# A change to a kernel

A Trainium2 kernel in Tile. Each change is traced through the code before it is run; then its result is given, and at the end why.

## The inputs

From the reference program:

~~~python
D_MODEL = 1024
BATCH = 1
SEQ = 1024
DEPTH = 1
DEC_BATCH = 8
DEC_SEQ = 4
PAST_LEN = 8192
PAGE_SIZE = 128
RET_HEADS = 4
RET_DK = D_MODEL // 8
RET_DV = 2 * RET_DK
RET_QK = RET_HEADS * RET_DK
RET_V = RET_HEADS * RET_DV
RET_CHUNK = 128
ROPE_BASE = 10000.0
SG_GROUPS = 4
SG_GW = D_MODEL // 8
SG_W = SG_GROUPS * SG_GW
SG_CHUNK = 128
X_HEADS = 4
X_DH = D_MODEL // 8
X_W = X_HEADS * X_DH
MEM_LEN = 256
N_BRANCH = 3
D_FF = 2816
CONV_W = 3
EPS = 1e-6
IN_WIDTHS = (RET_QK, RET_QK, RET_V, RET_V, SG_W, SG_W, X_W, N_BRANCH * D_MODEL)
IN_COLS = sum(IN_WIDTHS)
kernel_name = "retention_sgu_memxattn_convffn_step"
F32 = jnp.float32
_first_inputs = setup_inputs
_narrow_inputs = setup_inputs
~~~

The reference program's inputs, by name, type and shape:

~~~text
x_prompt: float32 [1, 1024, 1024]
x_sample: float32 [8, 4, 1024]
mem_prompt: float32 [1, 256, 1024]
state_ret: float32 [1, 8, 4, 128, 256]
state_conv: float32 [1, 8, 2, 5632]
cache_mem_k: float32 [1, 8, 256, 4, 128]
cache_mem_v: float32 [1, 8, 256, 4, 128]
norm_mix_g: float32 [1, 1024]
w_in: float32 [1, 1024, 7680]
b_gate: float32 [1, 3072]
ret_gn_g: float32 [1, 4, 256]
sg_ln_g: float32 [1, 512]
sg_ws: float32 [1, 4, 128, 128]
sg_bs: float32 [1, 4, 128]
mem_norm_g: float32 [1, 1024]
w_mem_kv: float32 [1, 1024, 1024]
w_br_ret: float32 [1, 1024, 1024]
w_br_sg: float32 [1, 512, 1024]
w_br_x: float32 [1, 512, 1024]
w_o: float32 [1, 1024, 1024]
norm_ffn_g: float32 [1, 1024]
w_up: float32 [1, 1024, 5632]
conv_w: float32 [1, 3, 5632]
conv_b: float32 [1, 5632]
w_down: float32 [1, 2816, 1024]
norm_final_g: float32 [1024]
~~~

## The kernel

This version passes the check below. Parts that the changes do not touch are left out, as marked.

~~~python
from collections import deque
from contextlib import ExitStack
import concourse.bass as bass
import concourse.tile as tile
from concourse import mybir
from concourse._compat import with_exitstack
F32 = mybir.dt.float32
F32R = mybir.dt.float32r
AF = mybir.ActivationFunctionType
ALU = mybir.AluOpType
AX = mybir.AxisListType
P = 128
D = 1024
TP = 1024
NSAMP = 32
T = TP + NSAMP
CH = ((0, 384), (384, 384), (768, 288))
H = 4
DK = 128
DV = 256
MEM = 256
NUP = 44
NFF = 22
EPS = 1e-6
NSLOT = 40
# ... lines 26 to 39 stand in the diff
    o += [("gc", 0), ("gc", 1)]
    o += [("bs", j) for j in range(4)]
    for m in range(8):
        if m < 6:
            o += [("gc", m + 2)]
        if m % 2 == 0:
            o += [("bx", m // 2)]
    o += [("ga", m) for m in range(8)]
    o += [("br", m) for m in range(8)]
    o += [("wo", m) for m in range(8)]
# ... lines 50 to 60 left out
SLABS = slab_order()
@with_exitstack
def step_kernel(ctx: ExitStack, tc: tile.TileContext, xT, memT, wslab, cst, ident_d, rope, vec, sgc, sgm, sgs,
                sret, kc, vc, hist, yT, sretp, cstate, ckT, cv, srets, sgv):
    nc = tc.nc
    cp = ctx.enter_context(tc.tile_pool(name="cp", bufs=1))
    wp = ctx.enter_context(tc.tile_pool(name="wp", bufs=1))
    sp = ctx.enter_context(tc.tile_pool(name="sp", bufs=1))
    app = ctx.enter_context(tc.tile_pool(name="app", bufs=2, space=bass.MemoryType.PSUM))
    pctx = ctx.enter_context(ExitStack())
    mpp = pctx.enter_context(tc.tile_pool(name="mpp", bufs=2, space=bass.MemoryType.PSUM))
    dp = ctx.enter_context(tc.tile_pool(name="dp", bufs=1, space=bass.MemoryType.DRAM))
    def slot(name, dt=F32, shape=None):
        return sp.tile(shape or [P, T], dt, tag="S", name=name, bufs=NSLOT)
    def small(name, shape, bufs=2):
        return cp.tile(shape, F32, tag=name, name=name, bufs=bufs)
    def mp():
        return mpp.tile([P, 3, 512], F32, tag="mp", name="mp")
    def ap():
        return app.tile([P, 512], F32, tag="ap", name="ap")
    def dma(out, in_):
        nc.sync.dma_start(out=out, in_=in_)
    def mm(out, l, r, start=True, stop=True):
        nc.tensor.matmul(out=out, lhsT=l, rhs=r, start=start, stop=stop)
    def act(out, in_, func=AF.Identity, scale=1.0, bias=0.0, **kw):
        nc.scalar.activation(out=out, in_=in_, func=func, scale=scale, bias=bias, **kw)
    def vtt(out, a, b, op):
        nc.vector.tensor_tensor(out=out, in0=a, in1=b, op=op)
    def ptt(out, a, b, op):
        nc.gpsimd.tensor_tensor(out=out, in0=a, in1=b, op=op)
    def stt(out, a, s, b, op0, op1):
        nc.vector.scalar_tensor_tensor(out=out, in0=a, scalar=s, in1=b, op0=op0, op1=op1)
    def f(t):
        return t.bitcast(F32)
# ... lines 95 to 98 left out
    raws, hil, wst = {}, {}, {"d": 0, "p": 0, "live": 0}
    def w_dma():
        i = wst["d"]
        if i < len(SLABS) and i - wst["p"] < 2:
            t = wp.tile([P, 1024], F32, tag="wr", name="wr", bufs=2)
            dma(t, wslab[i])
            raws[i] = t
            wst["d"] += 1
    def w_prep():
        i = wst["p"]
# ... lines 109 to 132 stand in the diff
    def step():
        while gens:
            try:
                next(gens[0])
                return True
            except StopIteration:
                gens.popleft()
        return False
    wait = []
    def later(n, fn):
        wait.append([n, fn])
    def hook(w=1.0):
        for e in wait:
            e[0] -= 1
        while wait and wait[0][0] <= 0:
            wait.pop(0)[1]()
        rate[1] += rate[0] * w
        while rate[1] >= 1.0:
            rate[1] -= 1.0
            step()
    def drain():
        while step():
            pass
    def fm(key, ops, kbase=0, free=True, corder=False):
        hi, lo = w_get(key)
        hv = hi.rearrange("p (k c) -> p k c", c=P)
        lv = lo.rearrange("p (k c) -> p k c", c=P)
        ps = mp()
        n = len(ops)
        if corder:
            w_ahead()
            for c, (c0, w) in enumerate(CH):
                for k in range(n):
                    rh, rl = ops[k]
                    for i, (a, r) in enumerate(((hv, rh), (hv, rl), (lv, rh))):
                        mm(ps[:, c, 0:w], a[:, kbase + k, :], r[:, c0:c0 + w],
                           start=(k == 0 and i == 0), stop=(k == n - 1 and i == 2))
                    hook(1.0 / 3)
        else:
            for k in range(n):
                rh, rl = ops[k]
                for i, (a, r) in enumerate(((hv, rh), (hv, rl), (lv, rh))):
                    for c, (c0, w) in enumerate(CH):
                        mm(ps[:, c, 0:w], a[:, kbase + k, :], r[:, c0:c0 + w],
                           start=(k == 0 and i == 0), stop=(k == n - 1 and i == 2))
                if k == 0 or k == 3:
                    w_ahead()
                hook()
        if free:
            w_free(key)
        return ps
    def tm(keys, ops, evac):
        ws = [w_get(k) for k in keys]
        wv = [(a.rearrange("p (k c) -> p k c", c=256), b.rearrange("p (k c) -> p k c", c=256)) for a, b in ws]
        for t in range(9):
            if t % 3 == 0:
                ps = mp()
            M = P if t < 8 else NSAMP
            o = ps[0:M, t % 3, 0:256]
            for k in range(8):
                wh, wl = wv[k // 4]
                ah, al = ops[k]
                sl = slice(t * P, t * P + M)
                mm(o, ah[:, sl], wh[:, k % 4, :], start=(k == 0), stop=False)
                mm(o, ah[:, sl], wl[:, k % 4, :], start=False, stop=False)
                mm(o, al[:, sl], wh[:, k % 4, :], start=False, stop=(k == 7))
                if k == 3 and t < 8:
                    hook()
            if t % 3 == 2:
                for j in range(3):
                    u = t - 2 + j
                    evac(u, ps[0:P if u < 8 else NSAMP, j, 0:256])
            if t == 1:
                w_ahead()
            if t < 8:
# ... lines 208 to 260 stand in the diff
            dma(xr[k], xT[k])
        cosT = slot("cosT")
        sinT = slot("sinT")
        cB = slot("cB")
        dma(ident, ident_d)
# ... lines 266 to 302 stand in the diff
            sw = slot("sw")
            out = slot(name)
            for (a, b) in ((0, 64), (64, 0)):
                for o, i in zip(seg(sw), psv(ps)):
                    nc.scalar.copy(out=o[a:a + 64], in_=i[b:b + 64])
            for o, i, c in zip(seg(out), psv(ps), seg(cosT)):
                vtt(o, i, c, ALU.mult)
            ptt(sw, sw, sinT, ALU.mult)
            vtt(out, out, sw, ALU.add)
            return out
        def silu_evac(ps):
            th = slot("th")
            out = slot("silu")
            scaled(out, ps)
            act(th, out, AF.Tanh, scale=0.5)
            stt(out, th, 1.0, out, ALU.add, ALU.mult)
# ... lines 319 to 327 stand in the diff
            s0 = [slot("s0", shape=[P, 4, DV]) for _ in range(2)]
            for i in range(2):
                dma(s0[i], sret[h, :, 4 * i:4 * i + 4, :])
            qs = qt[:, TP:T]
            ks = kt[:, TP:T]
# ... lines 333 to 338 stand in the diff
                nc.vector.bn_stats(out=bs[0:M], in_=src)
# ... lines 340 to 346 stand in the diff
                rt = slot("rt")
                rts[p] = rt
                for i in range(2):
                    sl = slice((2 * p + i) * P, (2 * p + i + 1) * P)
                    mm(a[:, i * P:(i + 1) * P], kt[:, sl], qt[:, sl])
                for i in range(2):
                    sl = slice((2 * p + i) * P, (2 * p + i + 1) * P)
                    nc.tensor.transpose(a[:, 256 + i * P:256 + (i + 1) * P], kt[:, sl], ident)
                vtt(rt[:, 0:256].rearrange("p (a b) -> p a b", a=2), a[:, 0:256].rearrange("p (a b) -> p a b", a=2),
                    cB[:, CDM + h * P:CDM + (h + 1) * P].unsqueeze(1).to_broadcast([P, 2, P]), ALU.mult)
                act(rt[:, 256:512], a[:, 256:512], scale=cB[:, CKD + h:CKD + h + 1])
            def B(n):
# ... lines 359 to 371 left out
                S[0] = new
                norm_rows(a[:, 256:512], rt[:, 512 + i * DV:512 + (i + 1) * DV], P, cB[:, CEQ + h:CEQ + h + 1])
            def C(p):
                rt = rts.pop(p)
                a = ap()
                for e in range(2):
                    for i in range(2):
                        nc.tensor.transpose(a[:, e * 256 + i * P:e * 256 + (i + 1) * P],
                                            rt[:, 512 + i * DV + e * P:512 + i * DV + (e + 1) * P], ident)
                for e in range(2):
                    stt(ot[e][:, p * 256:(p + 1) * 256], a[:, e * 256:(e + 1) * 256],
                        vecs[:, VGN + 2 * h + e:VGN + 2 * h + e + 1], silu[e][:, p * 256:(p + 1) * 256],
# ... lines 384 to 402 stand in the diff
                    norm_rows(sc[0][0:32, 0:256], st[0:32, 512:768], 32, cB[0:32, CES + h:CES + h + 1])
# ... lines 404 to 410 stand in the diff
                if i % 2:
                    later(2, lambda: dma(srets[h, :, 4 * (i // 2):4 * (i // 2) + 4, :], t))
            def SD():
                a = ap()
                for e in range(2):
                    nc.tensor.transpose(a[:, e * 32:e * 32 + 32], st[0:32, 512 + e * P:512 + (e + 1) * P],
                                        ident[0:32, 0:32])
                for e in range(2):
                    stt(ot[e][:, TP:T], a[:, e * 32:e * 32 + 32],
                        vecs[:, VGN + 2 * h + e:VGN + 2 * h + e + 1], silu[e][:, TP:T], ALU.mult, ALU.mult)
# ... lines 421 to 429 left out
        mops = []
        mss = []
        scr = [dp.tile([P, T], F32, name=f"scr{i}") for i in range(16)]
        scx = [dp.tile([P, T], F32, name=f"scx{i}") for i in range(8)]
        def memprep():
# ... lines 435 to 441 left out
            for i in range(2):
                hi = slot("mh", F32R, [P, 4, MEM])
                lo = slot("ml", F32R, [P, 4, MEM])
                for k in range(4):
                    g = vecs[:, VMN + 4 * i + k:VMN + 4 * i + k + 1]
                    act(hi[:, k, :], mraw[i][:, k, :], scale=g)
                    stt(lo[:, k, :], mraw[i][:, k, :], g, f(hi[:, k, :]), ALU.mult, ALU.subtract)
                    mops.append((hi[:, k, :], lo[:, k, :]))
                    yield
                sq = slot("msq", shape=[P, 4, MEM])
                ptt(sq, mraw[i], mraw[i], ALU.mult)
                yield
                vtt(sq[:, 0:2, :], sq[:, 0:2, :], sq[:, 2:4, :], ALU.add)
                o = s[:, i * MEM:(i + 1) * MEM]
                vtt(o, sq[:, 0, :], sq[:, 1, :], ALU.add)
                if i:
                    vtt(s[:, 0:MEM], s[:, 0:MEM], o, ALU.add)
# ... lines 459 to 543 stand in the diff
        sgS = slot("sgS")
        dma(sgC[:, 0:640], sgc[:, 0:640])
        dma(sgW[:, 0:1024], sgc[:, 640:1664])
        dma(sgS[:, 0:160], sgm)
        dma(sgS[0:32, 256:384], sgs)
        vt = lambda t: vg[t // 2][:, t % 2, :] if t < 8 else sgS[0:32, 512:1024]
        def sg_setup():
            vtt(sgW[:, 0:512].rearrange("p (a b) -> p a b", a=4), sgW[:, 0:512].rearrange("p (a b) -> p a b", a=4),
                sgS[:, 0:128].unsqueeze(1).to_broadcast([P, 4, P]), ALU.mult)
            vtt(sgS[0:32, 256:384].rearrange("p (a b) -> p a b", a=4),
                sgS[0:32, 256:384].rearrange("p (a b) -> p a b", a=4),
                sgS[0:32, 128:160].unsqueeze(1).to_broadcast([32, 4, 32]), ALU.mult)
# ... lines 556 to 558 left out
        def ln_row(t):
            M = P if t < 8 else 32
# ... lines 561 to 596 left out
        def kc_load(h):
            if h < H:
                kcl[h] = [slot("kc", shape=[P, 4, MEM]) for _ in range(2)]
                for i in range(2):
                    dma(kcl[h][i], kc[h, :, 4 * i:4 * i + 4, :])
        def vc_load(h):
            if h < H:
                vcl[h] = [slot("vc", shape=[P, 4, 2, P]) for _ in range(2)]
                for i in range(2):
                    dma(vcl[h][i], vc[h, :, 4 * i:4 * i + 4])
        def xattn(h):
            KT, VM = ktv
            q = xq[h]
            kcs = kcl.pop(h)
            vcs = vcl.pop(h)
            ox = slot("ox")
# ... lines 613 to 619 stand in the diff
                sm = small("xsm", [P, 2])
                rc = small("xrc", [P, 2])
                nc.vector.tensor_reduce(out=mx[0:M, 0:n], in_=src, axis=AX.X, op=ALU.max, negate=True)
                for i in range(n):
                    act(dst[:, i, :], src[:, i, :], AF.Exp, bias=mx[0:M, i:i + 1], accum_out=sm[0:M, i:i + 1])
                nc.vector.reciprocal(out=rc[0:M, 0:n], in_=sm[0:M, 0:n])
                for i in range(n):
                    nc.vector.tensor_scalar(out=dst[:, i, :], in0=dst[:, i, :], scalar1=rc[0:M, i:i + 1],
                                            scalar2=None, op0=ALU.mult)
# ... lines 629 to 686 left out
        def reload(idx, dst):
            raw = {}
# ... lines 689 to 697 left out
        scale = float(DK) ** -0.5
        def sv_unit(fh):
            def sv_evac(t, o):
                act(vt(t)[:, fh * 256:(fh + 1) * 256], o, AF.Gelu_apprx_tanh,
                    scale=rtok[0:P if t < 8 else NSAMP, t:t + 1])
# ... lines 703 to 711 left out
        rate[0] = 1.0
# ... lines 713 to 738 left out
        drain()
        rate[0] = 0.5
# ... lines 741 to 743 left out
        drain()
        rate[0] = 0.0
# ... lines 746 to 751 left out
        rate[0] = 1.0
        for m in range(8):
            if m < 6:
                thc.append(gate(("gc", m + 2), 2, m + 2))
            drain()
# ... lines 757 to 759 left out
        raw = {}
# ... lines 761 to 772 left out
        rate[0] = 1.0
# ... lines 774 to 787 left out
        drain()
        mops = []
# ... lines 790 to 802 left out
        ssq = slot("ssq")
        for m in range(8):
            ps = fm(("wo", m), mops)
            x2 = xres.pop(m)
            for o, i in zip(seg(x2), psv(ps)):
                stt(o, i, 0.5, o, ALU.mult, ALU.add)
            hh, hl = slot("hh", F32R), slot("hl", F32R)
            g = vecs[:, VNF + m:VNF + m + 1]
            act(hh, x2, scale=g)
            stt(hl, x2, g, f(hh), ALU.mult, ALU.subtract)
            h2.append((hh, hl))
            dma(scx[m], x2)
            if m == 0:
                ptt(ssq, x2, x2, ALU.mult)
            else:
                sq = slot("sq")
                ptt(sq, x2, x2, ALU.mult)
# ... lines 820 to 833 stand in the diff
        coll = slot("coll", shape=[P, NUP, 18])
        hsl = slot("hist")
        dma(hsl[:, 0:NUP * 16], hist)
        hv_ = hsl[:, 0:NUP * 16].rearrange("p (m b j) -> p m b j", b=8, j=2)
        x2t = []
        def conv(mt, ps):
            z = slot("z")
            zs = small("zs", [P, 8, 6], 2)
            nc.gpsimd.memset(z[:, 0:2], 0.0)
            nc.gpsimd.tensor_copy(zs[:, :, 0:2], hv_[:, mt])
            vtt(z[:, 2:770].rearrange("p (a b) -> p a b", a=2), ps[:, 0:2, 0:384],
                rst[:, 0:768].rearrange("p (a b) -> p a b", a=2), ALU.mult)
# ... lines 846 to 852 left out
            def steps():
                act(c[:, 0:TP], z[:, 2:1026], scale=w(2), bias=b)
                act(cs, zs[:, :, 2:6], scale=w(2), bias=b)
                nc.gpsimd.tensor_copy(coll[:, mt, 0:2], z[:, 1024:1026])
                nc.gpsimd.tensor_copy(coll[:, mt, 2:18].rearrange("p (b j) -> p b j", b=8), zs[:, :, 4:6])
                yield
                for j in (1, 0):
                    stt(c[:, 0:TP], z[:, j:j + TP], w(j), c[:, 0:TP], ALU.mult, ALU.add)
                    stt(cs, zs[:, :, j:j + 4], w(j), cs, ALU.mult, ALU.add)
                    yield
            return c, steps()
        acts = {}
        def gated_act(j, ca, ga, cb, gb):
# ... lines 866 to 872 stand in the diff
                ps = fm(("up", j), h2)
                if j == 0:
                    early["ps"] = ps
                    ps = fm(("up", NFF), h2)
                    drain()
                    ca, ga = early["a"]
                    cb, gb = conv(NFF, ps)
                    for _ in ga:
                        pass
                    act(ca, ca, AF.Gelu_apprx_tanh)
                    gens.append(gated_act(j, ca, ga, cb, gb))
                    continue
                ca, ga = conv(j, ps)
# ... lines 886 to 891 left out
                drain()
                gens.append(gated_act(j, ca, ga, cb, gb))
        def dn_get(g):
            ws = []
            for j in (2 * g, 2 * g + 1):
                hi, lo = w_get(("dn", j))
                ws.append((hi.rearrange("p (k c) -> p k c", c=P), lo.rearrange("p (k c) -> p k c", c=P)))
            return ws
        def terms(g, ws):
            r = []
            for x in range(2):
                ah, al = acts[2 * g + x]
                r += [(ws[x][0], ah), (ws[x][0], al), (ws[x][1], ah)]
            return r
        def dn_free(g):
            for j in (2 * g, 2 * g + 1):
                w_free(("dn", j))
                del acts[j]
        def down(g):
            ws = dn_get(g)
            tr = terms(g, ws)
            for m in range(8):
                ps = mp()
                for i, (a, r) in enumerate(tr):
                    for c, (c0, w) in enumerate(CH):
                        mm(ps[:, c, 0:w], a[:, m, :], r[:, c0:c0 + w], start=(i == 0), stop=(i == 5))
                for o, i in zip(seg(x2t[m]), psv(ps)):
                    vtt(o, o, i, ALU.add)
                if m == 1:
                    w_ahead()
# ... lines 922 to 973 stand in the diff
    c = np.zeros((P, NC_), np.float32)
    dk = float(DK) ** -0.5
    blk = (np.arange(32)[:, None] // 4 == np.arange(32)[None, :] // 4)
    ti = np.arange(32) % 4
    bm = (np.arange(32)[:, None] // 4 == np.arange(8)[None, :])
    for h in range(H):
        e = np.exp(-(n + 1.0) * lg[h])
        c[:, CDM + h * P:CDM + (h + 1) * P] = np.where(n[None, :] >= n[:, None], e[:, None] * dk, 0.0)
        c[:, CKD + h] = np.exp((127.0 - n) * lg[h]) * dk
# ... lines 983 to 990 stand in the diff
    ang = (pos[None, :] * inv[:, None]).astype(np.float32).astype(np.float64)
    co, si = np.cos(ang), np.sin(ang)
    rope = np.stack([np.concatenate([co, co]), np.concatenate([-si, si])]).astype(np.float32)
    sgm = np.zeros((P, 160), np.float32)
    sgm[:, 0:128] = n[None, :] >= n[:, None]
    sgm[0:32, 128:160] = blk & (ti[None, :] >= ti[:, None])
    return c, rope, sgm
def _layout(np, i):
    a = {k: np.asarray(v) for k, v in i.items()}
    g = lambda k: a[k][0]
    x = np.concatenate([a["x_prompt"][0], a["x_sample"].reshape(NSAMP, D)], 0)
# ... lines 1002 to 1004 left out
    w_in, mkv = g("w_in"), g("w_mem_kv")
    col = {"q": 0, "k": 512, "v": 1024, "g": 2048, "su": 3072, "sv": 3584, "xq": 4096,
           "ga": 4608, "gb": 5632, "gc": 6656}
    S = np.empty((len(SLABS), P, 1024), np.float32)
    def ktile(w, rows, cols):
        return w[rows[0]:rows[1], cols[0]:cols[1]].reshape(-1, P, cols[1] - cols[0]).transpose(1, 0, 2).reshape(P, -1)
    for n, key in enumerate(SLABS):
        t = key[0]
        m = key[1]
        full = (0, 1024)
        c128 = (m * P, m * P + P)
# ... lines 1016 to 1022 stand in the diff
            S[n] = ktile(w_in, full, (col[t] + m * P, col[t] + m * P + P))
        elif t in ("bs", "bx"):
            w = g("w_br_sg") if t == "bs" else g("w_br_x")
            S[n, :, 0:512] = ktile(w, (0, 512), (2 * m * P, 2 * m * P + P))
            S[n, :, 512:1024] = ktile(w, (0, 512), (2 * m * P + P, 2 * m * P + 2 * P))
        elif t == "br":
            S[n] = ktile(g("w_br_ret"), full, c128)
        elif t == "wo":
            S[n] = ktile(g("w_o"), full, c128)
        elif t == "up":
            S[n] = ktile(g("w_up"), full, c128)
# ... lines 1034 to 1042 left out
    ws, bs = g("sg_ws"), g("sg_bs")
# ... lines 1044 to 1082 left out
~~~

## The check

Each version is built for the chip and then run in the instruction-level simulator with its race detector on. The run must end, and the outputs must be finite and agree with the reference within bounds. A version can fail by a data race, a semaphore race, a deadlock, NaN or inf, wrong values, a read of memory that it has not written, or a refusal by the build. The simulator fills memory that was never written with NaN and refuses most reads of bytes that still belong to an earlier tile. Tile gives a tile its slot at its first write; tiles of one tag take their slots in the order in which the code first writes them, while other ready work may be reordered; a deadlock over slots is found when the kernel is built. The race detector takes semaphore waits and drains, with what follows from them, as order. Queue order serves between TensorE's matmuls and transposes, except in the row-tile case below; on another engine it does not order a compute instruction's write after an earlier compute instruction's read, whatever the distance. It also counts as data races, when nothing orders them, two engines on one PSUM bank and 32-partition quadrant, reads included; two matmuls from different row tiles of one tiling mode into one bank and quadrant; and two Pool instructions in which different Q7 cores both read or both write the same 16 partitions, the cores being counted from each operand's start partition. A wait on an engine's compute instruction covers its earlier compute instructions. Most reads of SBUF or PSUM bytes last written under another tensor's name are refused, padding included.

## Change 1, to the kernel above

~~~diff
--- before.py
+++ after.py
@@ -26,14 +26,14 @@
 VNM, VMN, VBG, VGN, VNF, VFN = 0, 8, 16, 40, 48, 56
 VCW, VCB = 64, 64 + 3 * NUP
 NV = VCB + NUP
-CDM, CQM, CDS, CKD, CEQ, CKS, CES = 0, 512, 768, 896, 900, 904, 936
-NC_ = 940
+CDM, CQM, CDS, CKD, CEQ, CKS, CES, CKM = 0, 512, 768, 896, 900, 904, 908, 912
+NC_ = 920
 def slab_order():
     o = []
     for h in range(H):
         o += [("q", h), ("k", h), ("g", 2 * h), ("g", 2 * h + 1), ("v", h, 0), ("v", h, 1)]
-    o += [("km", m) for m in range(4)] + [("vm", j) for j in range(4)]
-    o += [("su", m) for m in range(4)]
+    o += [("su", 0), ("km", 0), ("km", 1), ("su", 1), ("km", 2), ("km", 3)]
+    o += [("su", 2), ("vm", 0, 0), ("vm", 0, 1), ("su", 3), ("vm", 1, 0), ("vm", 1, 1)]
     o += [("sv", 0, 0), ("sv", 0, 1), ("xq", 0), ("sv", 1, 0), ("sv", 1, 1)]
     o += [("xq", m) for m in range(1, 4)]
     o += [("gb", m) for m in range(8)]
@@ -109,24 +109,28 @@
         while wst["d"] <= i:
             w_dma()
         raw = raws.pop(i)
-        hi = wp.tile([P, 1024], F32R, tag="wh", name="wh", bufs=3)
-        lo = wp.tile([P, 1024], F32R, tag="wl", name="wl", bufs=3)
+        if i < len(SLABS) - 1:
+            hi = wp.tile([P, 1024], F32R, tag="wh", name="wh", bufs=3)
+            lo = wp.tile([P, 1024], F32R, tag="wl", name="wl", bufs=3)
+        else:
+            hi, lo = slot("whs", F32R, [P, 1024]), slot("wls", F32R, [P, 1024])
+            wst["live"] -= 1
         nc.scalar.copy(out=hi, in_=raw)
-        (vtt if i % 2 and SLABS[i][0] in ("km", "vm") else ptt)(lo, raw, f(hi), ALU.subtract)
+        (vtt if i < 2 or SLABS[i][0] in ("km", "vm") and i % 2 else ptt)(lo, raw, f(hi), ALU.subtract)
         hil[SLABS[i]] = (hi, lo)
         wst["p"] += 1
         wst["live"] += 1
         w_dma()
     def w_get(key):
         while key not in hil:
-            assert wst["live"] < 3, key
+            assert wst["live"] < 3 or key in SLABS[-1:], key
             w_prep()
         return hil[key]
     def w_free(key):
         del hil[key]
         wst["live"] -= 1
     def w_ahead():
-        if wst["live"] < 3 and wst["p"] < len(SLABS):
+        if wst["live"] < 3 and wst["p"] < len(SLABS) - 1:
             w_prep()
     gens = deque()
     rate = [0.0, 0.0]
@@ -208,53 +212,70 @@
                 hook()
         for k in keys:
             w_free(k)
-    def split(src, name):
+    def split(src, name, sub=ptt):
         hi = slot(name + "h", F32R)
         lo = slot(name + "l", F32R)
         nc.scalar.copy(out=hi, in_=src)
-        ptt(lo, src, f(hi), ALU.subtract)
+        sub(lo, src, f(hi), ALU.subtract)
         return hi, lo
     def tcols(j):
         return (j * P, P) if j < 8 else (TP, NSAMP)
-    def rstd_tok(ssq, js, dst):
-        js = list(js)
+    def rstd_cols(src, w, dst, s3, fine=False):
+        hi, lo = s3[:, 0:w], s3[:, w:2 * w]
+        nc.scalar.copy(out=hi, in_=src)
+        vtt(lo, src, f(hi), ALU.subtract)
+        yield
         a = ap()
-        for j in js:
-            c0, w = tcols(j)
-            mm(a[0:w, j:j + 1], ssq[:, c0:c0 + w], ones)
-        grp = [(P, [j for j in js if j < 8]), (NSAMP, [j for j in js if j == 8])]
-        for w, g in grp:
-            if g:
-                s = slice(g[0], g[-1] + 1)
-                nc.vector.tensor_scalar(out=dst[0:w, s], in0=a[0:w, s], scalar1=1.0 / D, scalar2=EPS,
-                                        op0=ALU.mult, op1=ALU.add)
-                ptt(dst[0:w, s], dst[0:w, s], nhalf[0:w, s], ALU.pow)
-    def rstd_bc(src, js, out=None):
-        a = ap()
-        js = list(js)
-        base = tcols(js[0])[0]
-        end = base
-        for j in js:
-            c0, w = tcols(j)
-            mm(a[:, c0 - base:c0 - base + w], src[0:w, j:j + 1].to_broadcast([w, P]), ident[0:w, 0:w])
-            end = c0 + w
-        if out is None:
-            nc.scalar.copy(out=rst[:, base:end], in_=a[:, 0:end - base])
-        return a
+        mm(a[:, 0:w], ones, hi, stop=False)
+        mm(a[:, 0:w], ones, lo, start=False)
+        t = slot("rn")
+        ms, y2 = t[:, 0:w], t[:, w:2 * w]
+        act(dst, a[:, 0:w], AF.Abs_reciprocal_sqrt, scale=1.0 / D, bias=epst)
+        nc.vector.tensor_scalar(out=ms, in0=a[:, 0:w], scalar1=1.0 / D, scalar2=EPS, op0=ALU.mult, op1=ALU.add)
+        if fine:
+            yield
+        vtt(y2, dst, dst, ALU.mult)
+        vtt(y2, y2, ms, ALU.mult)
+        if fine:
+            yield
+        nc.vector.tensor_scalar(out=y2, in0=y2, scalar1=-0.5, scalar2=1.5, op0=ALU.mult, op1=ALU.add)
+        vtt(dst, dst, y2, ALU.mult)
+        yield
+    def rstd_all(src):
+        hi, lo = slot("rsh", F32R), slot("rsl", F32R)
+        nc.scalar.copy(out=hi, in_=src)
+        vtt(lo, src, f(hi), ALU.subtract)
+        yield
+        yield
+        ms, y2 = slot("rms"), slot("ry2")
+        for c0, w in CH:
+            a = ap()
+            mm(a[:, 0:w], ones, hi[:, c0:c0 + w], stop=False)
+            mm(a[:, 0:w], ones, lo[:, c0:c0 + w], start=False)
+            act(rst[:, c0:c0 + w], a[:, 0:w], AF.Abs_reciprocal_sqrt, scale=1.0 / D, bias=epst)
+            nc.vector.tensor_scalar(out=ms[:, c0:c0 + w], in0=a[:, 0:w], scalar1=1.0 / D, scalar2=EPS,
+                                    op0=ALU.mult, op1=ALU.add)
+            yield
+        vtt(y2, rst, rst, ALU.mult)
+        vtt(y2, y2, ms, ALU.mult)
+        nc.vector.tensor_scalar(out=y2, in0=y2, scalar1=-0.5, scalar2=1.5, op0=ALU.mult, op1=ALU.add)
+        vtt(rst, rst, y2, ALU.mult)
+        yield
     def scaled(t, ps):
         for o, i, r in zip(seg(t), psv(ps), seg(rst)):
             vtt(o, i, r, ALU.mult)
     with tc.manual_schedule():
         vecs = cp.tile([P, NV], F32, name="vecs")
         ident = cp.tile([P, P], F32, name="ident")
-        ones = cp.tile([P, 1], F32, name="ones")
+        ones = cp.tile([P, P], F32R, name="ones")
+        epst = cp.tile([P, 1], F32, name="epst")
         nhalf = cp.tile([P, 9], F32, name="nhalf")
         rst = cp.tile([P, T], F32, name="rst")
         rtok = cp.tile([P, 9], F32, name="rtok")
         xr = [slot("xr") for _ in range(8)]
         dma(vecs, vec)
+        dma(xr[0], xT[0])
         w_dma()
-        dma(xr[0], xT[0])
         dma(xr[1], xT[1])
         w_dma()
         for k in range(2, 8):
@@ -266,37 +287,51 @@
         dma(cosT, rope[0])
         dma(sinT, rope[1])
         dma(cB[:, 0:NC_], cst)
-        nc.vector.memset(ones, 1.0)
         nc.vector.memset(nhalf, -0.5)
+        warm = cp.tile([P, 9], F32, name="warm")
+        act(warm, nhalf)
+        nc.vector.memset(f(ones), 1.0)
+        nc.vector.memset(epst, EPS)
         hops = [(slot("hh", F32R), slot("hl", F32R)) for _ in range(8)]
-        sst = slot("sst")
-        w_prep()
         for k in range(8):
             hh, hl = hops[k]
             g = vecs[:, VNM + k:VNM + k + 1]
             act(hh, xr[k], scale=g)
             stt(hl, xr[k], g, f(hh), ALU.mult, ALU.subtract)
-            sq = slot("sq") if k else sst
-            if k % 2:
-                ptt(sq, xr[k], xr[k], ALU.mult)
-            else:
-                act(sq, xr[k], AF.Square)
-            if k:
-                vtt(sst, sst, sq, ALU.add)
+            if k == 0:
+                w_prep()
+        sst = xr[7]
         nc.vector.tensor_scalar(out=vecs[:, VBG:VBG + 32], in0=vecs[:, VBG:VBG + 32], scalar1=0.5, scalar2=None,
                                 op0=ALU.mult)
         def xnorm():
-            for _ in range(9):
-                yield
-            rstd_tok(sst, range(9), rtok)
+            for _ in range(5):
+                yield
+            for k in range(8):
+                act(xr[k], xr[k], AF.Square)
+                for a, b in {2: ((1, 0),), 4: ((3, 2), (3, 1)), 6: ((5, 4), (5, 3)), 7: ((7, 6), (7, 5))}.get(k, ()):
+                    vtt(xr[a], xr[a], xr[b], ALU.add)
+                yield
+            yield
+            yield from rstd_all(sst)
+            vtt(early["q"], early["q"], rst, ALU.mult)
+            vtt(early["k"], early["k"], rst, ALU.mult)
             yield
             for j in range(3):
-                rstd_bc(rtok, range(3 * j, 3 * j + 3))
+                a = ap()
+                for i in range(3):
+                    t = 3 * j + i
+                    c0 = t * P
+                    w = min(P, T - c0)
+                    nc.tensor.transpose(a[0:w, i * P:(i + 1) * P], rst[:, c0:c0 + w], ident)
+                n = 3 if j < 2 else 2
+                nc.vector.tensor_copy(rtok[:, 3 * j:3 * j + n], a[:, 0:384].rearrange("p (a b) -> p a b", b=P)[:, 0:n, 0])
+                if j == 2:
+                    nc.vector.tensor_copy(rtok[0:NSAMP, 8:9], a[0:NSAMP, 256:257])
                 yield
             vtt(cosT, cosT, rst, ALU.mult)
+            yield
             vtt(sinT, sinT, rst, ALU.mult)
             yield
-            early["q"] = rope_evac(early["ps"], "q")
         early = {}
         gens.append(xnorm())
         def rope_evac(ps, name):
@@ -319,9 +354,8 @@
             return out
         gam = [1.0 - 2.0 ** (-5 - h) for h in range(H)]
         outq = []
-        def retention(h, qt, kt, silu, V, st):
+        def retention(h, qt, kt, silu, V, st, s3):
             V8 = lambda n: V[n // 4][:, (n % 4) * 256:(n % 4) * 256 + 256]
-            vs = st[0:NSAMP, 256:512]
             ot = [slot("ort"), slot("ort")]
             rts = {}
             S = [None]
@@ -333,6 +367,7 @@
             qm = st[:, 0:256].rearrange("p (b t) -> p b t", b=8)
             kdm = [None]
             def norm_rows(src, dst, M, eps):
+                nc.scalar.copy(out=dst, in_=src)
                 bs = small("bst", [P, 6])
                 mv = small("mv", [P, 2])
                 rs = small("grs", [P, 1])
@@ -340,7 +375,7 @@
                 nc.vector.bn_aggr(out=mv[0:M], in_=bs[0:M])
                 ptt(rs[0:M], mv[0:M, 1:2], eps, ALU.add)
                 ptt(rs[0:M], rs[0:M], nhalf[0:M, 0:1], ALU.pow)
-                nc.vector.tensor_scalar(out=dst, in0=src, scalar1=mv[0:M, 0:1], scalar2=rs[0:M],
+                nc.vector.tensor_scalar(out=dst, in0=dst, scalar1=mv[0:M, 0:1], scalar2=rs[0:M],
                                         op0=ALU.subtract, op1=ALU.mult)
             def A(p):
                 a = ap()
@@ -384,19 +419,24 @@
                         ALU.mult, ALU.mult)
             def SA():
                 a = ap()
-                mm(a[0:32, 0:32], ks, qs)
-                nc.tensor.transpose(a[0:32, 128:256], ks, ident)
-                kdm[0] = slot("kdm", shape=[P, 8, P])
-                vtt(st[0:32, 768:800], a[0:32, 0:32], cB[0:32, CDS + 32 * h:CDS + 32 * h + 32], ALU.mult)
-                vtt(kdm[0][0:32], a[0:32, 128:256].unsqueeze(1).to_broadcast([32, 8, P]),
-                    cB[0:32, CKS + 8 * h:CKS + 8 * h + 8].unsqueeze(2).to_broadcast([32, 8, P]), ALU.mult)
-                ptt(qm, qs.unsqueeze(1).to_broadcast([P, 8, 32]),
+                ks3 = st[:, 928:1024]
+                nc.vector.tensor_copy(ks3.rearrange("p (a b) -> p a b", a=3), ks.unsqueeze(1).to_broadcast([P, 3, NSAMP]))
+                mm(a[0:96, 0:32], ks3, qs)
+                nc.tensor.transpose(a[0:96, 128:256], ks3, ident)
+                kdm[0] = slot("kdm", F32R, [P, 8, P])
+                vtt(st[0:96, 768:800], a[0:96, 0:32], cB[0:96, CDS + 32 * h:CDS + 32 * h + 32], ALU.mult)
+                act(st[0:96, 800:928], a[0:96, 128:256], scale=cB[0:96, CKS + h:CKS + h + 1])
+                nc.scalar.copy(out=s3[0:96, 256:416], in_=st[0:96, 768:928])
+                vtt(s3[64:96, 256:416], st[64:96, 768:928], f(s3[64:96, 256:416]), ALU.subtract)
+                vtt(kdm[0][0:96], f(s3[0:96, 288:416]).unsqueeze(1).to_broadcast([96, 8, P]),
+                    cB[0:96, CKM:CKM + 8].unsqueeze(2).to_broadcast([96, 8, P]), ALU.mult)
+                vtt(qm, qs.unsqueeze(1).to_broadcast([P, 8, 32]),
                     cB[:, CQM:CQM + 256].rearrange("p (b t) -> p b t", b=8), ALU.mult)
             sc = [None]
             def SC(i):
                 if i == 0:
                     sc[0] = ap()
-                    mm(sc[0][0:32, 0:256], st[0:32, 768:800], vs, stop=False)
+                    mm(sc[0][0:32, 0:256], s3[0:96, 256:288], s3[0:96, 0:256], stop=False)
                 for b in range(4 * i, 4 * i + 4):
                     mm(sc[0][0:32, 0:256], qm[:, b, :], s0[i][:, b % 4, :], start=False, stop=(b == 7))
                 if i == 1:
@@ -404,7 +444,7 @@
             def SB(i):
                 a = ap()
                 for j in range(2):
-                    mm(a[:, j * DV:(j + 1) * DV], kdm[0][0:32, 2 * i + j, :], vs)
+                    mm(a[:, j * DV:(j + 1) * DV], kdm[0][0:96, 2 * i + j, :], s3[0:96, 0:256])
                 t = s0[i // 2]
                 o = t[:, (2 * i) % 4:(2 * i) % 4 + 2, :].rearrange("p a b -> p (a b)")
                 stt(o, o, gam[h] ** 4, a, ALU.mult, ALU.add)
@@ -459,85 +499,97 @@
                 yield
         for h in range(H):
             rate[0] = 25.5 / 32 if h else 1.0
-            ps = fm(("q", h), hops)
-            if h:
-                qt = rope_evac(ps, "q")
-                kt = rope_evac(fm(("k", h), hops), "k")
-            else:
-                early["ps"] = ps
-                ps = fm(("k", h), hops)
-                drain()
-                qt = early["q"]
-                kt = rope_evac(ps, "k")
+            qt = rope_evac(fm(("q", h), hops), "q")
+            if h == 0:
+                early["q"] = qt
+            kt = rope_evac(fm(("k", h), hops), "k")
+            if h == 0:
+                early["k"] = kt
             silu = [silu_evac(fm(("g", 2 * h + e), hops)) for e in range(2)]
             drain()
             V = [slot("V") for _ in range(2)]
             st = slot("st")
-            def v_evac(t, o, V=V, st=st):
+            s3 = slot("s3", F32R)
+            def v_evac(t, o, V=V, st=st, s3=s3):
                 if t < 8:
                     act(V[t // 4][:, (t % 4) * 256:(t % 4) * 256 + 256], o, scale=rtok[:, t:t + 1])
                 else:
-                    act(st[0:NSAMP, 256:512], o, scale=rtok[0:NSAMP, 8:9])
+                    r = rtok[0:NSAMP, 8:9]
+                    for b in (0, 32, 64):
+                        act(s3[b:b + 32, 0:256], o, scale=r)
+                    act(st[32:64, 256:512], o, scale=r)
+                    vtt(s3[32:64, 0:256], st[32:64, 256:512], f(s3[32:64, 0:256]), ALU.subtract)
             if h == H - 1:
                 gens.append(memprep())
                 rate[0] = 1.0
             tm((("v", h, 0), ("v", h, 1)), hops, v_evac)
             drain()
-            gens.append(retention(h, qt, kt, silu, V, st))
-        rate[0] = 0.8
+            gens.append(retention(h, qt, kt, silu, V, st, s3))
         kt_m = slot("ktm", shape=[P, 4, MEM])
         v_m = slot("vm", shape=[P, 2, 512])
         mrs = cp.tile([P, 2], F32, name="mrs")
-        rstd_tok(mss[0], range(2), mrs)
         mbc = slot("mbc")
-        ps1 = mp()
-        ps = mp()
-        for m in range(4):
+        def mem_norm():
+            mr3 = slot("mr3", F32R)
+            yield from rstd_cols(mss[0][:, 0:MEM], MEM, mbc[:, 0:MEM], mr3)
+            a = ap()
+            for i in range(2):
+                nc.tensor.transpose(a[:, i * P:(i + 1) * P], mbc[:, i * P:(i + 1) * P], ident)
+            nc.vector.tensor_copy(mrs, a[:, 0:256].rearrange("p (a b) -> p a b", b=P)[:, :, 0])
+            yield
+        def k_unit(m):
             hi, lo = w_get(("km", m))
             hv = hi.rearrange("p (k c) -> p k c", c=P)
             lv = lo.rearrange("p (k c) -> p k c", c=P)
-            o = ps1[:, m, 0:MEM] if m < 3 else ps[:, 2, 0:MEM]
+            ps = mp()
+            o = ps[:, 0, 0:MEM]
             for k in range(8):
                 rh, rl = mops[k]
                 for i, (a, r) in enumerate(((hv, rh), (hv, rl), (lv, rh))):
                     mm(o, a[:, k, :], r, start=(k == 0 and i == 0), stop=(k == 7 and i == 2))
-                if k == 1 or k == 5:
+                if k == 1:
                     w_ahead()
                 if k % 4 == 3:
                     hook()
             w_free(("km", m))
-            if m == 2:
-                nc.scalar.copy(out=mbc[:, 0:MEM], in_=rstd_bc(mrs, range(2), out=mbc)[:, 0:MEM])
-                vtt(kt_m[:, 0:3, :], ps1[:, 0:3, 0:MEM], mbc[:, 0:MEM].unsqueeze(1).to_broadcast([P, 3, MEM]), ALU.mult)
-        for j in range(4):
-            hi, lo = w_get(("vm", j))
-            hv = hi.rearrange("p (k c) -> p k c", c=512)
-            lv = lo.rearrange("p (k c) -> p k c", c=512)
-            for k in range(2):
-                kk = 2 * j + k
-                ah, al = mops[kk]
-                for t in range(2):
-                    ts_ = slice(t * P, (t + 1) * P)
-                    mm(ps[:, t, :], ah[:, ts_], hv[:, k, :], start=(kk == 0), stop=False)
-                    mm(ps[:, t, :], ah[:, ts_], lv[:, k, :], start=False, stop=False)
-                    mm(ps[:, t, :], al[:, ts_], hv[:, k, :], start=False, stop=(kk == 7))
-                w_ahead()
-                hook()
-            w_free(("vm", j))
-        vtt(kt_m[:, 3, :], ps[:, 2, 0:MEM], mbc[:, 0:MEM], ALU.mult)
-        for t in range(2):
-            act(v_m[:, t, :], ps[:, t, :], scale=mrs[:, t:t + 1])
-        dma(ckT, kt_m)
-        dma(cv, v_m)
-        ktv = [kt_m.rearrange("p a b -> p (a b)"), v_m.rearrange("p a b -> p (a b)")]
+            vtt(kt_m[:, m, :], o, mbc[:, 0:MEM], ALU.mult)
+        def v_unit(m):
+            keys = (("vm", m, 0), ("vm", m, 1))
+            wv = [[x.rearrange("p (k c) -> p k c", c=256) for x in w_get(k)] for k in keys]
+            ps = mp()
+            for t in range(2):
+                o = ps[:, t, 0:256]
+                for k in range(8):
+                    wh, wl = wv[k // 4]
+                    ah, al = [x[:, t * P:(t + 1) * P] for x in mops[k]]
+                    mm(o, ah, wh[:, k % 4, :], start=(k == 0), stop=False)
+                    mm(o, ah, wl[:, k % 4, :], start=False, stop=False)
+                    mm(o, al, wh[:, k % 4, :], start=False, stop=(k == 7))
+                    if k % 4 == 3:
+                        hook()
+                if t == 0:
+                    w_ahead()
+            for k in keys:
+                w_free(k)
+            vtt(v_m[:, :, m * 256:(m + 1) * 256], ps[:, 0:2, 0:256], mrs.unsqueeze(2).to_broadcast([P, 2, 256]), ALU.mult)
         su = []
+        rate[0] = 27 / 40
+        gens.appendleft(mem_norm())
         for m in range(4):
             ps = fm(("su", m), hops)
             t = slot("su")
             scaled(t, ps)
             act(t, t, AF.Gelu_apprx_tanh)
             su.append(t)
+            if m < 2:
+                k_unit(2 * m)
+                k_unit(2 * m + 1)
+            else:
+                v_unit(m - 2)
         drain()
+        later(2, lambda: dma(ckT, kt_m))
+        later(2, lambda: dma(cv, v_m))
+        ktv = [kt_m.rearrange("p a b -> p (a b)"), v_m.rearrange("p a b -> p (a b)")]
         vg = [slot("vg", shape=[P, 2, 512]) for _ in range(4)]
         sgC = slot("sgC")
         sgW = slot("sgW")
@@ -613,7 +665,7 @@
             ys = slot("ys")
             qm = ys[:, 0:256].rearrange("p (b t) -> p b t", b=8)
             qmask = cB[:, CQM:CQM + 256].rearrange("p (b t) -> p b t", b=8)
-            ptt(qm, q[:, TP:T].unsqueeze(1).to_broadcast([P, 8, 32]), qmask, ALU.mult)
+            vtt(qm, q[:, TP:T].unsqueeze(1).to_broadcast([P, 8, 32]), qmask, ALU.mult)
             xt = {}
             def soft(src, dst, M, n):
                 mx = small("xmx", [P, 2])
@@ -820,14 +872,9 @@
                 vtt(ssq, ssq, sq, ALU.add)
             xload(m + 2)
         def fnorm():
-            for _ in range(8):
-                yield
-            rstd_tok(ssq, range(9), rtok)
-            yield
-            yield
-            for j in range(3):
-                rstd_bc(rtok, range(3 * j, 3 * j + 3))
-                yield
+            for _ in range(3):
+                yield
+            yield from rstd_all(ssq)
             early["a"] = conv(0, early["ps"])
         gens.append(fnorm())
         rate[0] = 1.0
@@ -866,7 +913,7 @@
             yield from gb
             vtt(ca, ca, cb, ALU.mult)
             yield
-            acts[j] = split(ca, "ac")
+            acts[j] = split(ca, "ac", vtt if j == NFF - 1 else ptt)
             yield
         def up(g):
             for j in (2 * g, 2 * g + 1):
@@ -922,52 +969,84 @@
                 step()
             dn_free(g)
         G = NFF // 2
+        FG = 2
         up(0)
         for m in range(8):
             x2t.append(slot("x2"))
             dma(x2t[m], scx[m])
         for g in range(1, G):
             up(g)
-            down(g - 1)
-        drain()
-        dma(cstate, coll)
-        pctx.close()
-        tp_ = ctx.enter_context(tc.tile_pool(name="tpp", bufs=6, space=bass.MemoryType.PSUM))
+            if g <= G - FG:
+                down(g - 1)
         ssf = slot("ssf")
-        rsy = cp.tile([P, 9], F32, name="rsy")
-        ws = dn_get(G - 1)
-        tr = terms(G - 1, ws)
-        FCH = ((0, 512, range(0, 4)), (512, 256, range(4, 6)), (768, 288, range(6, 9)))
+        rsy = slot("rsy")
+        sy3 = slot("sy3", F32R)
+        FCH = ((0, 512), (512, 288), (800, 256))
         def fin(c):
-            c0, w, js = FCH[c]
-            rstd_tok(ssf, js, rsy)
-            yield
-            a = rstd_bc(rsy, js, out=rsy)
-            for m in range(8):
-                y = slot("y")
-                stt(y[:, 0:w], x2t[m][:, c0:c0 + w], vecs[:, VFN + m:VFN + m + 1], a[:, 0:w], ALU.mult, ALU.mult)
-                dma(yT[m, :, c0:c0 + w], y[:, 0:w])
-                if m % 4 == 3:
-                    yield
-        for c, (c0, w, js) in enumerate(FCH):
-            for m in range(8):
-                ps = tp_.tile([P, 512], F32, tag="tp", name="tp")
-                for i, (a, r) in enumerate(tr):
-                    mm(ps[:, 0:w], a[:, m, :], r[:, c0:c0 + w], start=(i == 0), stop=(i == 5))
-                o = x2t[m][:, c0:c0 + w]
-                vtt(o, o, ps[:, 0:w], ALU.add)
-                if m == 0:
-                    act(ssf[:, c0:c0 + w], o, AF.Square)
+            c0, w = FCH[c]
+            r = rsy[:, c0:c0 + w]
+            if c < 2:
+                yield
+            yield from rstd_cols(ssf[:, c0:c0 + w], w, r, sy3, fine=True)
+            for m in range(0, 8, 2):
+                y = slot("y", shape=[P, 2, 512])
+                for i in range(2):
+                    if i or c < 2:
+                        ptt(y[:, i, 0:w], x2t[m + i][:, c0:c0 + w], r, ALU.mult)
+                    else:
+                        stt(y[:, i, 0:w], x2t[m + i][:, c0:c0 + w], vecs[:, VFN + m + i:VFN + m + i + 1], r,
+                            ALU.mult, ALU.mult)
+                if c == 2:
+                    dma(yT[m:m + 2, :, c0:c0 + w].rearrange("m p t -> p m t"), y[:, :, 0:w])
                 else:
-                    sq = slot("sq")
-                    act(sq[:, 0:w], o, AF.Square)
-                    ptt(ssf[:, c0:c0 + w], ssf[:, c0:c0 + w], sq[:, 0:w], ALU.add)
-                if m >= 2:
-                    step()
+                    later(2, lambda m=m, y=y: dma(yT[m:m + 2, :, c0:c0 + w].rearrange("m p t -> p m t"),
+                                                  y[:, :, 0:w]))
+                yield
+        trs = []
+        def fin_evac(c, m, ps):
+            c0, w = FCH[c]
+            o = x2t[m][:, c0:c0 + w]
+            vtt(o, o, ps, ALU.add)
+            if m == 0:
+                act(ssf[:, c0:c0 + w], o, AF.Square)
+            else:
+                sq = slot("sq")
+                act(sq[:, 0:w], o, AF.Square)
+                vtt(ssf[:, c0:c0 + w], ssf[:, c0:c0 + w], sq[:, 0:w], ALU.add)
+            if c < 2 or m % 2:
+                act(o, o, scale=vecs[:, VFN + m:VFN + m + 1])
+        rate[0] = 1.0
+        for c, (c0, w) in enumerate(FCH):
+            for ms in ((range(0, 6), (6, 7)) if c == 0 else (range(0, 3), range(3, 6), (6, 7))):
+                pss = {}
+                for m in ms:
+                    if m % 3 == 0:
+                        ps = mp()
+                    pss[m] = ps[:, m % 3, 0:w]
+                if c == 2 and 7 in pss:
+                    pss[7] = ap()[:, 0:w]
+                for x in range(FG):
+                    if c == 0 and m == 5:
+                        while wst["p"] < len(SLABS):
+                            w_prep()
+                        if x == FG - 1:
+                            drain()
+                            dma(cstate, coll)
+                        trs.append(terms(G - FG + x, dn_get(G - FG + x)))
+                    for m in ms:
+                        for i, (a, r) in enumerate(trs[x]):
+                            mm(pss[m], a[:, m, :], r[:, c0:c0 + w], start=(x == 0 and i == 0),
+                               stop=(x == FG - 1 and i == 5))
+                        if x == FG - 1:
+                            if m % 3 == 2 or m == 7 or (m == 6 and c == 2):
+                                for u in ms:
+                                    if m - m % 3 <= u <= m and (c < 2 or m < 7 or u == 7):
+                                        fin_evac(c, u, pss[u])
+                            if c:
+                                hook()
             drain()
             gens.append(fin(c))
         drain()
-        dn_free(G - 1)
 def _consts(np):
     lg = np.log1p(-2.0 ** (-5.0 - np.arange(4))).astype(np.float32).astype(np.float64)
     n = np.arange(P)
@@ -983,8 +1062,11 @@
         c[:, CEQ + h] = EPS * np.exp(-2.0 * (n + 1.0) * lg[h])
         es = np.exp(-(ti + 1.0) * lg[h])
         c[0:32, CDS + 32 * h:CDS + 32 * h + 32] = np.where(blk & (ti[None, :] >= ti[:, None]), es[:, None] * dk, 0.0)
-        c[0:32, CKS + 8 * h:CKS + 8 * h + 8] = bm * (np.exp((3.0 - ti) * lg[h]) * dk)[:, None]
+        c[0:32, CKS + h] = np.exp((3.0 - ti) * lg[h]) * dk
         c[0:32, CES + h] = EPS * np.exp(-2.0 * (ti + 1.0) * lg[h])
+    c[0:32, CKM:CKM + 8] = bm
+    for a, b in ((CDS, CDS + 128), (CKS, NC_)):
+        c[32:64, a:b] = c[64:96, a:b] = c[0:32, a:b]
     c[:, CQM:CQM + 256] = bm.T.reshape(1, 256)
     inv = np.power(np.float32(10000.0), -np.arange(0, DK, 2, dtype=np.float32) / np.float32(DK))
     pos = np.concatenate([np.arange(TP), 8192 + ti]).astype(np.float32)
@@ -1016,7 +1098,7 @@
         if t == "km":
             S[n] = ktile(mkv, full, c128)
         elif t == "vm":
-            S[n] = ktile(mkv, (m * 256, m * 256 + 256), (512, 1024))
+            S[n] = ktile(mkv, (key[2] * 512, key[2] * 512 + 512), (512 + m * 256, 768 + m * 256))
         elif t in ("v", "sv"):
             S[n] = ktile(w_in, (key[2] * 512, key[2] * 512 + 512), (col[t] + m * 256, col[t] + m * 256 + 256))
         elif t in col:
~~~

### Trace

1. Hunks in order.
 - Constants: `NC_` 940 to 920, adds `CKM`; slab order interleaves `su` with `km`/`vm`.
 - `w_prep`: the last slab goes to "S" slots `whs`/`wls`; `w_get` and `w_ahead` limits follow.
 - `split` takes `sub`; `rstd_tok`/`rstd_bc` become `rstd_cols`/`rstd_all`, using `ones` as [P,P] F32R.
 - Prologue: `epst`, `warm`, reordered loads; squares are taken in place in `xr`.
 - `xnorm`: scales `early["q"]` and `early["k"]`, transposes `rst` into `rtok`.
 - Retention: `s3` F32R; sample work stacked on 96 partitions; `norm_rows` copies first.
 - Head loop and memory: `k_unit`, `v_unit`, `mem_norm`; `ckT`/`cv` stores through `later`.
 - `xattn`: `qm` moves to Vector. `fnorm` uses `rstd_all`.
 - Tail: `FG = 2`, new `FCH`, `fin`, `fin_evac`, stores through `later`.
 - `_consts` and `_layout` follow.

2. Constants. `CKS`=904 to 907, `CES`=908 to 911, `CKM`=912 to 919, `NC_`=920: disjoint. Columns 768:896 and 904:920 of rows 0:32 are copied to rows 32:64 and 64:96. `CDS`, `CKS` and `CKM` are read on 96 rows, and each row is filled. Closed.

3. Last slab. At the tail, `down` has run for groups 0 to 8, so `dn` 18 to 21 remain. Do four live slabs fit three `wh` slots? Slabs 18, 19 and 20 take the three; `i < len(SLABS) - 1` is false for 21, which takes `whs`/`wls`. The `wst["live"] -= 1` cancels its increment. The slab-order tail is left out, but the count agrees with that guard.

4. `ones`. `nc.vector.memset(f(ones), 1.0)` writes all 128 columns and is printed before its first matmul. 1.0 is exact in any rounding. Whether the builder objects to an F32 view writing an F32R operand is not shown by the code, and the Trainium skill does not say. It stays a small risk.

5. `xnorm` trips. Five yields, eight square yields, one more, then `rstd_all` yields 2 + 3 + 1: 20 in all. Step 21 reads `early["q"]` and `early["k"]`. `fm` gives eight hooks at rate 1, so `k` is set after 16 hooks, in time. Both ropes are traced with unscaled `cosT`, which is scaled only later, so q and k are normalised once. The first silu evacuation comes after hook 24, with `rst` complete by step 20 or 21. The square tree: k=2 gives 1+0, k=4 gives 3+2+1, k=6 gives 5+4+3, k=7 gives 7+6+5. All eight reach `sst = xr[7]`. Closed.

6. Stacked sample state. `s3[0:96, 0:256]` holds v high, v low, v high. `s3[0:96, 256:416]` holds high, high, low of scores and scaled keys. The K=96 product is hi·hi + hi·lo + lo·hi, as intended. Columns 768:800, 800:928, 928:1024 of `st` do not overlap `qm` (0:256) or the output (512:768). Vector operand pairs start in the same quadrant: `st[32:64]` with `s3[32:64]`, `st[64:96]` with `s3[64:96]`. `norm_rows` has Scalar and Vector read one bank; Tile serialises same-bank accesses within a tensor, so no collision.

7. Memory units. `mem_norm` is put first by `appendleft`. `su 0` gives 8 hooks at 27/40, at least five steps; `mbc` is finished by the second resume and `mrs` by the third. `k_unit` and `v_unit` then read written bytes. The `ckT`/`cv` stores wait two hooks; later `tm` hooks fire them.

8. Tail PSUM. `mpp` 2 × 3 banks plus `app` 2 is 8. For c=0, m 0 to 5 take two `mp` tiles, each m one bank. In c=2, `pss[7]` uses an `ap` tile of 256 columns. `trs` is appended only when `m == 5` left from the preceding loop, twice, and `drain()` precedes `terms(10, ...)`, so `acts[20]` and `acts[21]` exist. Closed.

9. Deferred stores. In `fin`, c < 2 issues `later(2, lambda ...: dma(yT[m:m + 2, ...]))`. `later` only appends to `wait`; the sole consumer is `hook`, which decrements, pops entries at 0, then steps. `drain` is `while step(): pass` and never touches `wait`. Are all entries consumed?
 Yields of `fin(0)`: 1 for `c < 2`, then `rstd_cols` with `fine=True` yields 4, so stores for m=0, 2, 4, 6 are queued in steps 6, 7, 8, 9.
 In c=1 the inner `if c: hook()` runs once per m at x=1: 3 + 3 + 2 = 8 hooks. At rate 1.0 with a remainder below 1, each hook makes exactly one step. Hook 6 queues m=0, hook 7 queues m=2, hook 8 fires m=0 and queues m=4. `drain()` queues m=6. In c=2, hook 1 fires m=2 and hook 2 fires m=4 and m=6. So chunk 0 is complete.

10. Same count for `fin(1)`, which runs in c=2. Again 8 hooks: hook 6 queues m=0, hook 7 queues m=2, hook 8 fires m=0 and queues m=4. `drain()` queues m=6. The left counts are 1, 2, 2. Then `gens.append(fin(2))` and the final `drain()`; `fin(2)` issues direct `dma` and contains no hook. The next printed line is `def _consts(np):`. No line flushes `wait`, and this hunk is printed without a gap.

11. Consequence. `yT[2:8, :, 512:800]` is never stored. Could another store cover it? Chunk 0 covers 0:512 and chunk 2 covers 800:1056; chunk 1 alone covers 512:800. So six of eight feature blocks for 288 tokens stay as the output buffer began. The simulator fills unwritten memory with NaN, so the finite check meets NaN there; a zero-filled output would instead give wrong values.

12. Weighing. The lost stores are certain on every schedule, since they are decided while the code is traced. The `ones` view is only a possible refusal. No race or slot cycle was found. The forecast is NaN in the y output, with wrong values as the alternative if output buffers begin finite.

Verdict before the run: it produces NaN or inf (chance of passing: 6 in 100).

### Result

The version produced NaN or inf.

~~~text
output 0 (1, 1024, 1024): relative error nan (under 2e-2 is asked for); farthest at (0, 512, 256): nan for 0.6660199761390686; 221184 of 1048576 elements are not finite
output 1 (8, 4, 1024): relative error 3.802e-05 (under 2e-2 is asked for); farthest at (5, 0, 445): -1.2150392532348633 for -1.2155715227127075
output 2 (1, 1, 4, 128, 256): relative error 7.193e-06 (under 2e-2 is asked for); farthest at (0, 0, 3, 2, 52): -1.1666820049285889 for -1.1668727397918701
output 3 (1, 1, 2, 5632): relative error 1.344e-06 (under 2e-2 is asked for); farthest at (0, 0, 1, 5522): -3.345856189727783 for -3.345871925354004
output 4 (1, 1, 256, 4, 128): relative error 4.381e-07 (under 2e-2 is asked for); farthest at (0, 0, 86, 0, 108): 2.3977391719818115 for 2.3977296352386475
output 5 (1, 1, 256, 4, 128): relative error 4.384e-07 (under 2e-2 is asked for); farthest at (0, 0, 49, 2, 86): -6.293654441833496 for -6.293644905090332
output 6 (1, 8, 4, 128, 256): relative error 5.505e-05 (under 2e-2 is asked for); farthest at (0, 3, 1, 2, 235): -0.4239376485347748 for -0.4235025942325592
output 7 (1, 8, 2, 5632): relative error 2.430e-05 (under 2e-2 is asked for); farthest at (0, 5, 1, 3272): 7.449278354644775 for 7.448858261108398
output 8 (1, 8, 4, 512): relative error 6.101e-07 (under 2e-2 is asked for); farthest at (0, 4, 0, 372): 7.819701671600342 for 7.819718837738037
~~~

## Trying a fix

Steps 9 to 11 found it: the last three `later` stores of `fin(1)` never fire. Output 0's 221184 non-finite elements equal 6 × 128 features × 288 tokens, and (0, 512, 256) opens block 2 at token 512. The repair must empty `wait` before `fin(2)` takes slots.

~~~diff
--- before.py
+++ after.py
@@ -1047,4 +1047,6 @@
             drain()
             gens.append(fin(c))
+        while wait:
+            hook(0.0)
         drain()
 def _consts(np):
~~~

`hook(0.0)` adds nothing to `rate[1]`, which is below 1, so it only counts down `wait` and issues the m = 2, 4 and 6 stores; the loop ends. They are traced before `fin(2)` asks for its `rn` and `y` slots, so no slot waits on a store still to come. The remaining risk is a wrong value in chunk 0 or 1 that the nan error hid; outputs 1 to 8 agree, which makes it small. Chance of passing: 94 in 100.

The patched version passed the check.

The run confirms that the stores `fin(1)` left in `wait` were the only failure the check sees; the patched version was not run on a chip. It cures the fault, keeps the deferral and gives up nothing of the change. "must empty `wait` before `fin(2)` takes slots" is more than was shown: no run tried a flush after the last `drain()`. Outputs 1 to 8 hold nothing of `yT` chunks 0 and 1, so their agreement bears on that risk only through the code that those chunks share with them.

## Why change 1 failed

The rule comes from the code: a callback given to `later` emits its instruction only if a later `hook` counts it down, and `drain` runs generators alone. Before the change `fin` called `dma(yT[m, :, c0:c0 + w], y[:, 0:w])` directly, so draining the generator was enough. A chip would be harmed too, since no instruction writes that region and it keeps whatever the buffer held; the NaN fill is the checker's.

The trace in hindsight. Steps 9 and 10 decided it, and step 11 named the region that the result shows. The result settles step 11's doubt, since the unwritten output read as NaN. It also settles step 4's, since the build took the `f(ones)` memset. Step 3 rested partly on the left-out end of the slab order; the patched version passed with it unchanged. The trace named no second fault, and the last run showed none.

To carry over. When direct stores become deferred callbacks counted down by a hook, count the hooks left after the last callback is queued, and check that something empties the queue before the kernel ends.
